# A change to a kernel

A Trainium2 kernel in Tile. Each change is traced through the code before it is run; then its result is given, and at the end why.

## The inputs

From the reference program:

~~~python
D_MODEL = 2048
BATCH = 1
SEQ = 256
DEPTH = 1
D_MIX = D_MODEL
D_LRU = D_MIX // 2
D_RET = D_MIX - D_LRU
LRU_BLOCKS = 8
LRU_BLOCK_W = D_LRU // LRU_BLOCKS
CONV_W = 4
LRU_C = 8.0
RET_HEADS = 8
RET_HD = D_RET // RET_HEADS
CHUNK = 128
ROPE_BASE = 10000.0
D_FF = ((8 * D_MODEL + 3 * 256 - 1) // (3 * 256)) * 256
EPS = 1e-6
SPLITS = (D_LRU, 2 * D_LRU, 2 * D_LRU + D_RET, 2 * D_LRU + 2 * D_RET, 2 * D_LRU + 3 * D_RET)
D_IN = 2 * D_LRU + 4 * D_RET
kernel_name = "hymba_rglru_retention_hybrid"
_drawn_inputs = setup_inputs
def setup_inputs(seed: int = 0) -> dict:
    key = jax.random.key(seed)
    ks = jax.random.split(key, 20)
    f32 = jnp.float32
    def nrm(k, shape, scale):
        return jax.random.normal(k, shape, f32) * scale
    u = jax.random.uniform(ks[8], (DEPTH, D_LRU), f32, 0.9, 0.999)
    s = u ** (1.0 / LRU_C)
    lru_lambda = jnp.log(s) - jnp.log1p(-s)
    return {
        "x": nrm(ks[0], (BATCH, SEQ, D_MODEL), 1.0),
        "ln1_w": 1.0 + nrm(ks[1], (DEPTH, D_MODEL), 0.02),
        "w_in": nrm(ks[2], (DEPTH, D_MODEL, D_IN), D_MODEL ** -0.5),
        "conv_w": nrm(ks[3], (DEPTH, CONV_W, D_LRU), CONV_W ** -0.5),
        "conv_b": nrm(ks[4], (DEPTH, D_LRU), 0.01),
        "gate_a_w": nrm(ks[5], (DEPTH, LRU_BLOCKS, LRU_BLOCK_W, LRU_BLOCK_W), LRU_BLOCK_W ** -0.5),
        "gate_a_b": nrm(ks[6], (DEPTH, D_LRU), 0.01),
        "gate_x_w": nrm(ks[7], (DEPTH, LRU_BLOCKS, LRU_BLOCK_W, LRU_BLOCK_W), LRU_BLOCK_W ** -0.5),
        "gate_x_b": nrm(ks[9], (DEPTH, D_LRU), 0.01),
        "lru_lambda": lru_lambda,
        "ret_gn_w": 1.0 + nrm(ks[10], (DEPTH, D_RET), 0.02),
        "w_out": nrm(ks[11], (DEPTH, D_MIX, D_MODEL), D_MIX ** -0.5),
        "ln2_w": 1.0 + nrm(ks[12], (DEPTH, D_MODEL), 0.02),
        "w_ffn_gate": nrm(ks[13], (DEPTH, D_MODEL, D_FF), D_MODEL ** -0.5),
        "w_ffn_up": nrm(ks[14], (DEPTH, D_MODEL, D_FF), D_MODEL ** -0.5),
        "w_ffn_down": nrm(ks[15], (DEPTH, D_FF, D_MODEL), D_FF ** -0.5),
        "final_norm_w": 1.0 + nrm(ks[16], (D_MODEL,), 0.02),
    }
def setup_inputs(seed=0):
    import zlib
    import numpy as np
    out = dict(_drawn_inputs(seed))
    spreads = {}
    factors = {'ln1_w': 2.929,
     'conv_b': 9.048,
     'gate_a_b': 64.0,
     'gate_x_b': 64.0,
     'ret_gn_w': 6.952,
     'ln2_w': 4.275,
     'final_norm_w': 8.456}
    for name, (base, spread) in spreads.items():
        noise = np.random.default_rng([zlib.crc32(name.encode()), seed]).standard_normal(out[name].shape)
        drawn = base * np.exp(spread * noise) if base else spread * noise
        out[name] = __import__('jax').numpy.asarray(drawn.astype(out[name].dtype))
    for name, factor in factors.items():
        out[name] = (out[name] * factor).astype(out[name].dtype)
    return out
~~~

## The kernel

This version passes the check below. Parts that the changes do not touch are left out, as marked.

~~~python
import math
from contextlib import ExitStack
import concourse.bass as bass
import concourse.tile as tile
from concourse import mybir
from concourse._compat import with_exitstack
F32 = mybir.dt.float32
F32R = mybir.dt.float32r
AF = mybir.ActivationFunctionType
ALU = mybir.AluOpType
PSUM = bass.MemoryType.PSUM
P = 128
D = 2048
S = 256
KT = D // P
DFF = 5632
FT = DFF // P
NLRU = 8
NH = 8
EPS = 1e-6
TINY = 1e-30
C_LN1, C_LN2, C_CW, C_CB, C_BA, C_BX, C_LAM, C_GN = 0, 16, 32, 64, 72, 80, 88, 96
N_SMALL = 104
SUMMED = ((), (4, 5), (1, 2, 3)) + ((0, 1, 2, 3),) * 10
SUMMED_OUT, SUMMED_FFN = (4, 5), (0, 1, 2, 3)
PLAIN = ((4, 5, 6, 7, 0, 1, 2, 3),) * 2 + (tuple(range(8)),) * 11
STEPS = ("pppspppspp", "ppspdpspsdp", "pspsdpsdpsdp") + ("psdhsdhsdhsdhp",) * 9 + ("psdpsdpsddp",)
EARLY_DOWN = (0, 1, 2)
SUMMED_DOWN = (9, 12, 15, 17, 19), (5, 7, 9, 11, 13, 15, 17)
ORDER_DOWN = (3, 4, 0, 5, 6, 1, 7, 8, 2) + tuple(range(9, 22)), tuple(range(22))
@with_exitstack
def tile_hymba_layer(ctx: ExitStack, tc: tile.TileContext, A: dict, out: bass.AP):
    nc = tc.nc
    v, act, pool, pe = nc.vector, nc.scalar, nc.gpsimd, nc.tensor
    cpool = ctx.enter_context(tc.tile_pool(name="consts", bufs=1))
    apool = ctx.enter_context(tc.tile_pool(name="acts", bufs=60))
    edge = ctx.enter_context(tc.tile_pool(name="edge", bufs=1, side="right"))
    edge.tile([P, 24], F32, name="edge_pad")
    kept_stack = ctx.enter_context(ExitStack())
    xpool = kept_stack.enter_context(tc.tile_pool(name="resid", bufs=8, side="right"))
    rpool = ctx.enter_context(tc.tile_pool(name="raw", bufs=6))
    wpool = ctx.enter_context(tc.tile_pool(name="split", bufs=4))
    early = ctx.enter_context(ExitStack())
    epool = early.enter_context(tc.tile_pool(name="conv", bufs=2))
    tpool = early.enter_context(tc.tile_pool(name="tmp", bufs=6))
    late, resid = [], [xpool]
    more_raw, more_split, counts = [], [], [0, 0]
    pmm = ctx.enter_context(tc.tile_pool(name="pmm", bufs=4, space=PSUM))
    paux = ctx.enter_context(tc.tile_pool(name="paux", bufs=4, space=PSUM))
    counter = [0]
    def nm(s):
        counter[0] += 1
        return f"{s}_{counter[0]}"
    def act_tile(name, dt=F32):
        return apool.tile([P, 512], dt, tag="act", name=nm(name))
    def res_tile(name, dt=F32):
        return resid[0].tile([P, 512], dt, tag="xh", name=nm(name))
    def split_tiles():
        counts[0] += 1
        n = counts[0] % (4 + len(more_split))
        p = more_split[n - 4] if n >= 4 else wpool
        return [p.tile([P, 1024], F32R, tag=g, name=nm(g)) for g in ("wh", "wl")]
    def raw_tile():
        counts[1] += 1
        p = more_raw[0] if more_raw and counts[1] % 4 == 0 else rpool
        return p.tile([P, 1024], F32, tag="raw", name=nm("raw"))
    def late_tile(name, dt=F32):
        return late[0].tile([P, 512], dt, tag="late", name=nm(name))
    def tmp(name):
        return tpool.tile([P, S], F32, tag="tmp", name=nm(name))
    def bank(name):
        return pmm.tile([P, 512], F32, tag="mm", name=nm(name))
    def aux(name):
        return paux.tile([P, 512], F32, tag="aux", name=nm(name))
    xt = []
    for i in range(KT // 2):
        xt.append(xpool.tile([P, 512], F32, tag="xh", name=f"x_{i}"))
    small = cpool.tile([P, N_SMALL], F32, name="small")
    def xs(k):
        return xt[k // 2][:, (k % 2) * S : (k % 2) * S + S]
    ident = cpool.tile([P, P], F32, name="ident")
    ones = cpool.tile([P, P], F32, name="ones")
    eps_t = cpool.tile([P, 1], F32, name="eps_t")
    v.memset(ones, 1.0)
    v.memset(eps_t, EPS)
    warm = cpool.tile([P, 1], F32, name="warm")
    act.activation(out=warm, in_=eps_t, func=AF.Tanh)
    ps_warm = aux("warm")
    for _ in range(9):
        pe.matmul(ps_warm[:, :P], ones, ones, start=True, stop=True)
    def col(c):
        return small[:, c : c + 1]
    def split(dst_h, dst_l, src):
        act.copy(out=dst_h, in_=src)
        v.tensor_tensor(out=dst_l, in0=src, in1=dst_h.bitcast(F32), op=ALU.subtract)
    class Unit:
        n_loads = 2
        def __init__(self, src, pieces=1, before=None, after=None):
            self.src, self.pieces, self.before, self.after = src, pieces, before, after
            self.h, self.l = [], []
        def load(self, j):
            raw = raw_tile()
            h, l = split_tiles()
            n = 1024 // self.pieces
            for p in range(self.pieces):
                o = p * n
                nc.sync.dma_start(out=raw[:, o : o + n], in_=self.src[:, j * 1024 + o : j * 1024 + o + n])
                if self.before:
                    self.before(j * self.pieces + p)
            for p in range(self.pieces):
                o = p * n
                split(h[:, o : o + n], l[:, o : o + n], raw[:, o : o + n])
                if self.after:
                    self.after(j * self.pieces + p)
            self.h.append(h)
            self.l.append(l)
        def part(self, k, w, c0, cw):
            o = k * w + c0
            j, o = o // 1024, o % 1024
            return self.h[j][:, o : o + cw], self.l[j][:, o : o + cw]
    halfway = []
    program = []
    def mm_fm1(ps, wh, wl, hl, first, last):
        pe.matmul(ps, wh, hl[:, :S], start=first, stop=False)
        pe.matmul(ps, wh, hl[:, S:], start=False, stop=False)
        pe.matmul(ps, wl, hl[:, :S], start=False, stop=last)
    def mm_tm(ps, hl, t, wh, wl, first, last):
        if isinstance(hl, tuple):
            h, l, o = hl
            ah, al = h[:, o + t * P : o + t * P + P], l[:, o + t * P : o + t * P + P]
        else:
            ah, al = hl[:, t * P : t * P + P], hl[:, S + t * P : S + t * P + P]
        pe.matmul(ps, ah, wh, start=first, stop=False)
        pe.matmul(ps, ah, wl, start=False, stop=False)
        pe.matmul(ps, al, wh, start=False, stop=last)
    def halves(ps, dst):
        act.copy(out=dst, in_=ps[:, S : 2 * S])
        v.tensor_tensor(out=dst, in0=ps[:, :S], in1=dst, op=ALU.add)
    def fm_tile(unit, acts, order, post, room=bank):
        def run():
            ps = room("fm")
            for n in range(0, len(order), 2):
                if n == 8 and halfway:
                    halfway.pop()()
                two = [(*unit.part(k, P, 0, P), acts[k]) for k in order[n : n + 2]]
                for i, (wh, _, hl) in enumerate(two):
                    pe.matmul(ps, wh, hl, start=n + i == 0, stop=False)
                for i, (_, wl, hl) in enumerate(two):
                    pe.matmul(ps[:, :S], wl, hl[:, :S], start=False, stop=n + i == len(order) - 1)
            post(ps)
        program.append(([unit], run))
    def tm_block(units, acts, post, together=1, split=()):
        pieces = [(0, 0, 512)] + [(1, c0, cw) for c0, cw in split or [(0, 512)]]
        ps = {}
        def mm(unit, i, k, piece):
            t, c0, cw = piece
            wh, wl = unit.part(k, 512, c0, cw)
            first, last = i == 0 and k == 0, i == len(units) - 1 and k == 3
            mm_tm(ps[piece][:, c0 : c0 + cw], acts(4 * i + k), t, wh, wl, first, last)
        def chunk(first, group):
            def run():
# ... lines 162 to 177 left out
        for i in range(n):
            program.append(([units[i]], chunk(i, [units[i]])))
        program.append((units[n:], chunk(n, units[n:])))
    later = []
    def defer(steps, f):
        later.append([steps, f])
    def tick():
        due = []
        for e in later:
            e[0] -= 1
        due = [e for e in later if e[0] <= 0]
        for e in due:
            later.remove(e)
        for e in due:
            e[1]()
    def rsqrt_small(dst, var, scale, n):
        t0 = cpool.tile([P, n], F32, name=nm("rs0"))
        t1 = cpool.tile([P, n], F32, name=nm("rs1"))
        act.activation(out=t1, in_=var, func=AF.Sqrt, scale=scale, bias=eps_t)
        v.tensor_scalar(out=t0, in0=var, scalar1=scale, scalar2=EPS, op0=ALU.mult, op1=ALU.add)
        v.reciprocal(out=t1, in_=t1)
        v.tensor_tensor(out=t0, in0=t0, in1=t1, op=ALU.mult)
        v.tensor_tensor(out=t0, in0=t0, in1=t1, op=ALU.mult)
        v.tensor_scalar(out=t0, in0=t0, scalar1=-0.5, scalar2=1.5, op0=ALU.mult, op1=ALU.add)
        v.tensor_tensor(out=dst, in0=t0, in1=t1, op=ALU.mult)
    def rms_scale(sumsq, r_tok, r_bc, then=None):
        ps = aux("rms")
        for t in range(2):
            pe.matmul(ps[:, 2 * t : 2 * t + 2], sumsq[:, t * P : t * P + P], ones[:, 0:2], start=True, stop=True)
        rsqrt_small(r_tok, ps[:, 0:4:2], 1.0 / D, 2)
        dg = tmp("diag")
        for t in range(2):
            v.tensor_scalar(
                out=dg[:, t * P : t * P + P], in0=ident, scalar1=r_tok[:, t : t + 1], scalar2=None, op0=ALU.mult
            )
        def spread():
            ps2 = aux("rmsb")
            pe.matmul(ps2[:, :S], ones, dg, start=True, stop=True)
            act.copy(out=r_bc, in_=ps2[:, :S])
            if then:
                then()
        halfway.append(spread)
    r1_tok = cpool.tile([P, 2], F32, name="r1_tok")
    r1 = cpool.tile([P, S], F32, name="r1")
    r2_tok = cpool.tile([P, 2], F32, name="r2_tok")
    sumsq = cpool.tile([P, 512], F32, name="sumsq")
    u = [None] * KT
    def make_u(k):
        hl = act_tile("u", F32R)
        act.activation(out=hl[:, :S], in_=xs(k), func=AF.Copy, scale=col(C_LN1 + k))
        v.scalar_tensor_tensor(
            out=hl[:, S:], in0=xs(k), scalar=col(C_LN1 + k), in1=hl[:, :S].bitcast(F32),
            op0=ALU.mult, op1=ALU.subtract,
        )
        u[k] = hl
    def squares():
        for i in range(KT // 2):
            sq = act_tile("sq") if i else sumsq
            act.activation(out=sq, in_=xt[i], func=AF.Square)
            if i:
                pool.tensor_tensor(out=sumsq, in0=sumsq, in1=sq, op=ALU.add)
        pool.tensor_tensor(out=sumsq[:, :S], in0=sumsq[:, :S], in1=sumsq[:, S:], op=ALU.add)
    gw = [None] * 4
    c2 = cpool.tile([P, NLRU], F32, name="c2")
    xcs = [None] * NLRU
    xc = [None] * 4
    tt = [None] * 4
    iu = [None] * 4
    hs = [None] * 4
    def pair(lst, n, name):
        if lst[n // 2] is None:
            lst[n // 2] = act_tile(name)
        return lst[n // 2][:, (n % 2) * S : (n % 2) * S + S]
    def load_gates():
        for i in range(4):
            raw = act_tile("gw")
            nc.sync.dma_start(out=raw, in_=A["gates"][i])
            gw[i] = (act_tile("gh", F32R), act_tile("gl", F32R))
            split(gw[i][0], gw[i][1], raw)
    def lru_decay():
        lam = small[:, C_LAM : C_LAM + NLRU]
        n8 = [P, NLRU]
        al, e, q, s, p = (cpool.tile(n8, F32, name=nm("lam")) for _ in range(5))
# ... lines 261 to 278 left out
    def lru_in(n, ps):
        xe = epool.tile([P, 260], F32, tag="xe", name=nm("xe"))
        pool.memset(xe[:, 0:3], 0.0)
        t = tmp("lx")
        halves(ps, t)
# ... lines 284 to 292 left out
    def lru_gate(n):
        c = pair(xc, n, "xc")
        ps = aux("gate")
        for g in range(2):
            wh, wl = (w[:, (n % 2) * 256 + g * P : (n % 2) * 256 + g * P + P] for w in gw[n // 2])
            mm_fm1(ps[:, g * S : g * S + S], wh, wl, xcs[n], True, True)
        r, i = tmp("r"), tmp("i")
        act.activation(out=r, in_=ps[:, :S], func=AF.Sigmoid, bias=col(C_BA + n))
# ... lines 301 to 303 left out
        v.tensor_scalar(out=t, in0=t, scalar1=TINY, scalar2=None, op0=ALU.max)
        pool.tensor_tensor(out=pair(iu, n, "iu"), in0=i, in1=c, op=ALU.mult)
    root = [None] * 4
    def lru_roots():
        for i in range(4):
            root[i] = act_tile("root")
            act.activation(out=root[i], in_=tt[i], func=AF.Sqrt)
    def lru_scan(n):
        t, s = pair(tt, n, "tt"), pair(root, n, "root")
        p, a, b = tmp("p"), tmp("a"), tmp("b")
        v.scalar_tensor_tensor(out=p, in0=t, scalar=1.0, in1=s, op0=ALU.add, op1=ALU.mult)
        v.reciprocal(out=p, in_=p)
        v.scalar_tensor_tensor(out=a, in0=t, scalar=1.0, in1=s, op0=ALU.subtract, op1=ALU.mult)
        v.scalar_tensor_tensor(out=a, in0=a, scalar=-1.0, in1=p, op0=ALU.mult, op1=ALU.mult)
        act.activation(out=b, in_=s, func=AF.Square)
        v.tensor_tensor(out=b, in0=b, in1=t, op=ALU.add)
        v.tensor_tensor(out=b, in0=b, in1=p, op=ALU.mult)
        v.tensor_tensor(out=b, in0=b, in1=pair(iu, n, "iu"), op=ALU.mult)
        v.tensor_tensor_scan(out=pair(hs, n, "hs"), data0=a, data1=b, initial=0.0, op0=ALU.mult, op1=ALU.add)
    y, yf = [None] * (KT // 2), [None] * (KT // 2)
    def y_half(k):
        if k % 2 == 0:
            yf[k // 2] = act_tile("yf")
        return yf[k // 2][:, (k % 2) * S : (k % 2) * S + S]
    def y_done(k):
        if k % 2:
            y[k // 2] = Left(yf[k // 2], k // 2 in SUMMED_OUT)
    def lru_out(n, ps):
        g, q = tmp("g"), tmp("q")
        halves(ps, g)
        v.tensor_tensor(out=g, in0=g, in1=r1, op=ALU.mult)
        act.activation(out=q, in_=g, func=AF.Square, scale=math.sqrt(0.044715))
        v.scalar_tensor_tensor(out=q, in0=q, scalar=1.0, in1=g, op0=ALU.add, op1=ALU.mult)
        act.activation(out=q, in_=q, func=AF.Tanh, scale=math.sqrt(2.0 / math.pi))
        v.scalar_tensor_tensor(out=g, in0=q, scalar=1.0, in1=g, op0=ALU.add, op1=ALU.mult)
        v.scalar_tensor_tensor(
            out=y_half(n), in0=g, scalar=0.5, in1=pair(hs, n, "hs"), op0=ALU.mult, op1=ALU.mult
        )
        y_done(n)
        cb, t = divmod(n, 2)
        htok[cb, t] = res_tile("htok")
        nc.sync.dma_start(out=htok[cb, t], in_=A["x_tok"][t * P : t * P + P, cb * 512 : cb * 512 + 512])
    trig = [None]
    cr = cpool.tile([P, S], F32, name="cr")
    sr = cpool.tile([P, S], F32, name="sr")
    decay = [None] * NH
    qk = {}
    vv = [None] * 4
    sg = [None] * 4
    oo = [None] * 4
    def load_ret():
        for h in range(NH):
            decay[h] = act_tile("decay")
            pool.dma_start(out=decay[h][:, :384], in_=A["decay"][h])
    def rope_tables():
        pool.tensor_tensor(out=cr, in0=trig[0][:, :S], in1=r1, op=ALU.mult)
        pool.tensor_tensor(out=sr, in0=trig[0][:, S:], in1=r1, op=ALU.mult)
    half = {}
    def qk_half(which, j, e, ps):
        t = tmp("qk")
        halves(ps, t)
        half[(which, j, e)] = t
        if e == 1:
            a, b = half.pop((which, j, 0)), t
            o = act_tile("rope")
            m, n = tmp("m"), tmp("n")
            pool.tensor_tensor(out=m, in0=b, in1=sr, op=ALU.mult)
            pool.tensor_tensor(out=n, in0=a, in1=sr, op=ALU.mult)
            v.tensor_tensor(out=a, in0=a, in1=cr, op=ALU.mult)
            v.tensor_tensor(out=b, in0=b, in1=cr, op=ALU.mult)
            for g in range(2):
                rows, cs = slice(64 * g, 64 * g + 64), slice(S * g, S * g + S)
# ... lines 376 to 378 left out
    def v_out(c, t, ps):
        vv[2 * t + c] = act_tile("v")
        act.activation(out=vv[2 * t + c], in_=ps, func=AF.Copy, scale=r1_tok[:, t : t + 1])
    def rg_out(c, t, ps):
        g, s = act_tile("rg"), act_tile("sg")
        act.activation(out=g, in_=ps, func=AF.Copy, scale=r1_tok[:, t : t + 1])
        act.activation(out=s, in_=g, func=AF.Tanh, scale=0.5)
        v.scalar_tensor_tensor(out=s, in0=s, scalar=1.0, in1=g, op0=ALU.add, op1=ALU.mult)
        sg[2 * t + c] = s
    def head(h):
        cs = slice(S * (h % 2), S * (h % 2) + S)
        q, k = qk[("q", h // 2)][:, cs], qk[("k", h // 2)][:, cs]
        ps = aux("sc")
        pe.matmul(ps[:, 0:S], k[:, 0:P], q, start=True, stop=True)
        pe.matmul(ps[:, S : S + P], k[:, P:S], q[:, P:S], start=True, stop=True)
        sc = act_tile("sc")
        v.tensor_tensor(out=sc[:, :384], in0=ps[:, :384], in1=decay[h][:, :384], op=ALU.mult)
        def pv():
            c, o = h // 4, (h % 4) * P
            po = aux("pv")
            v0, v1 = vv[c][:, o : o + P], vv[2 + c][:, o : o + P]
            pe.matmul(po[:, 0:P], sc[:, 0:P], v0, start=True, stop=True)
            pe.matmul(po[:, P : 2 * P], sc[:, P : 2 * P], v0, start=True, stop=False)
            pe.matmul(po[:, P : 2 * P], sc[:, 2 * P : 3 * P], v1, start=False, stop=True)
            for t in range(2):
                if oo[2 * t + c] is None:
                    oo[2 * t + c] = act_tile("o")
                act.copy(out=oo[2 * t + c][:, o : o + P], in_=po[:, t * P : t * P + P])
                st = epool.tile([P, 6], F32, tag="st", name=nm("st"))
# ... lines 408 to 410 left out
    mv = cpool.tile([P, 16, 2], F32, name="mv")
    gr = cpool.tile([P, 16], F32, name="gr")
    gnh = cpool.tile([P, NH], F32, name="gnh")
    gm = cpool.tile([P, 16], F32, name="gm")
# ... lines 415 to 417 left out
        v.scalar_tensor_tensor(out=gm[:, ns], in0=mv[:, ns, 0], scalar=-1.0, in1=gr[:, ns], op0=ALU.mult, op1=ALU.mult)
        for t in range(2):
            o = oo[2 * t + c]
            for h in range(4):
                n = 8 * c + 4 * t + h
                oh = o[:, h * P : h * P + P]
                act.activation(out=oh, in_=oh, func=AF.Identity, scale=gr[:, n : n + 1], bias=gm[:, n : n + 1])
            v.tensor_tensor(out=o, in0=o, in1=sg[2 * t + c], op=ALU.mult)
        if c == 0:
            v.tensor_scalar(out=gnh, in0=small[:, C_GN : C_GN + NH], scalar1=0.5, scalar2=None, op0=ALU.mult)
    def ret_y(h):
        ps = aux("yt")
        for t in range(2):
            o = oo[2 * t + h // 4][:, (h % 4) * P : (h % 4) * P + P]
            pe.transpose(ps[:, t * P : t * P + P], o, ident)
        act.activation(out=y_half(NLRU + h), in_=ps[:, :S], func=AF.Copy, scale=gnh[:, h : h + 1])
        y_done(NLRU + h)
    hh = [None] * (KT // 2)
    htok = {}
    class Left:
        names = ("a11", "a21", "a12", "a22", "s1", "s2", "s3", "s4")
        def __init__(self, f, sums):
            self.h, self.l = [act_tile("ah", F32R)], [act_tile("al", F32R)]
            split(self.h[0], self.l[0], f)
            if sums:
                a11, a21, a12, a22 = (f[:, n * P : n * P + P] for n in range(4))
                g = act_tile("s")
                s1, s2, s3, s4 = (g[:, n * P : n * P + P] for n in range(4))
                v.tensor_tensor(out=s1, in0=a22, in1=a21, op=ALU.subtract)
                v.tensor_tensor(out=s2, in0=a11, in1=s1, op=ALU.add)
                v.tensor_tensor(out=s3, in0=a11, in1=a21, op=ALU.subtract)
                v.tensor_tensor(out=s4, in0=a12, in1=s2, op=ALU.subtract)
                self.h.append(act_tile("sh", F32R))
                self.l.append(act_tile("sl", F32R))
                split(self.h[1], self.l[1], g)
        def __getitem__(self, which):
            n = self.names.index(which)
            o = n % 4 * P
            return self.h[n // 4][:, o : o + P], self.l[n // 4][:, o : o + P]
    sq2 = cpool.tile([P, 2, 4], F32, name="sq2")
    v2 = cpool.tile([P, 2], F32, name="v2")
    turns = []
    kept = nc.dram_tensor("kept_rows", (4, 2, P, 512), F32, kind="Internal").ap()
    def out_post(d):
        def turn(p):
            pt, f = room(d)("ht"), act_tile("hf")
            for c in range(2):
                for t in range(2):
                    h = htok[p // 2, t][:, (p % 2) * S + c * P : (p % 2) * S + c * P + P]
                    pe.transpose(pt[:, c * S + t * P : c * S + t * P + P], h, ident)
            for c in range(2):
                cs = slice(c * S, c * S + S)
                act.activation(out=f[:, cs], in_=pt[:, cs], func=AF.Copy, scale=col(C_LN2 + 2 * p + c))
            hh[p] = Left(f, p in SUMMED_FFN)
        def post(c, ps):
            cb, t = 2 * d + int(c[2]) - 1, int(c[1]) - 1
            h = htok[cb, t]
            v.tensor_tensor(out=h, in0=ps, in1=h, op=ALU.add)
            act.activation(out=act_tile("junk"), in_=h, func=AF.Square, accum_out=sq2[:, t, cb : cb + 1])
            act.dma_start(out=kept[cb, t], in_=h)
            if t:
                turns.extend(lambda p=p: turn(p) for p in (2 * cb, 2 * cb + 1))
            if (cb, t) == (3, 1):
                v.tensor_reduce(out=v2, in_=sq2, axis=mybir.AxisListType.X, op=ALU.add)
                rsqrt_small(r2_tok, v2, 1.0 / D, 2)
        return post
    NB = DFF // 512
    ff = [None] * (FT // 2)
    class Quad:
        n_loads = 2
        def __init__(self, src, sums, before=None):
            self.src, self.sums, self.before = src, sums, before
            self.parts = {}
            self.apart = False
        def cut(self, names, raw):
            if self.apart:
                for n, name in enumerate(names):
                    self.parts[name] = act_tile("bh", F32R), act_tile("bl", F32R)
                    split(*self.parts[name], raw[:, n * 512 : n * 512 + 512])
                return
            h, l = split_tiles()
            split(h, l, raw)
            for n, name in enumerate(names):
                self.parts[name] = h[:, n * 512 : n * 512 + 512], l[:, n * 512 : n * 512 + 512]
        def load(self, half):
            r = raw_tile()
            nc.sync.dma_start(out=r, in_=self.src[:, half * 1024 : half * 1024 + 1024])
            if half == 0 and self.before:
                self.before()
            if not self.sums:
                self.cut(("b22", "b21") if half else ("b11", "b12"), r)
                return
            if half == 0:
                self.ra = r
                self.parts["b11"] = act_tile("bh", F32R), act_tile("bl", F32R)
                split(*self.parts["b11"], r[:, :512])
                return
            self.cut(("b22", "b21"), r)
            self.add(r)
            self.cut(("t1", "t3"), self.ra)
            self.cut(("t2", "t4"), r)
        def add(self, r):
            b11, b12, b22, b21 = self.ra[:, :512], self.ra[:, 512:], r[:, :512], r[:, 512:]
            for dst, a, b in ((b11, b11, b12), (b12, b12, b22), (b22, b11, b22), (b21, b22, b21)):
                v.tensor_tensor(out=dst, in0=a, in1=b, op=ALU.add)
    EIGHT = (
# ... lines 524 to 526 left out
    LAST = tuple(e for c in ("c11", "c21", "c12", "c22") for e in EIGHT if e[0] == c)
    SEVEN = (
# ... lines 529 to 531 left out
    DIRECT = ("c11", "a12", "b21"), ("c21", "a22", "t4"), ("c12", "s4", "b22")
    def room(m):
        return (aux, bank)[m % 2]
    def three(p, left, right, first, last, onto=False):
        (ah, al), (bh, bl) = left, right
        pe.matmul(p, ah, bh, start=first, stop=False, skip_group_check=onto)
        pe.matmul(p, ah, bl, start=False, stop=False, skip_group_check=onto)
        pe.matmul(p, al, bh, start=False, stop=last, skip_group_check=onto)
    def block(index, quads, lefts, post, ps, tail, early={}, ordered=False):
        n = len(quads) - 2
        todo = []
        for i, q in enumerate(quads[:n]):
            todo += [(i, *e, 0, 512) for e in (DIRECT if isinstance(q, Direct) else SEVEN if q.sums else EIGHT)]
        for c, c0, cw, *some in tail:
            four = [(n, c, a, b, c0, cw, i) for i in range(n, len(quads)) for o, a, b in EIGHT if o == c[:3]]
            todo += four[some[0] if some else slice(None)]
        firsts, lasts = {}, {}
        for m, (_, c, *_) in enumerate(todo):
            firsts.setdefault(c, m)
            lasts[c] = m
        closed = {c: max([firsts[c]] + [m for m, e in enumerate(todo) if e[:2] < (n,) and e[1] == c]) for c in early}
        at = [0]
        onto = {e[0] for e in EIGHT} if any(isinstance(q, Direct) for q in quads) else ()
        def step(i):
            def run():
                while at[0] < len(todo) and todo[at[0]][0] == i:
                    m, (_, c, a, b, c0, cw, *q) = at[0], todo[at[0]]
                    first = firsts[c] == m and c not in onto
                    if first:
                        ps[c] = room(index + (c[0] == "p" or len(c) > 3))(c)
                    q = q[0] if q else i
                    right = tuple(t[:, c0 : c0 + cw] for t in quads[q].parts[b])
                    p, shut = ps[c][:, c0 : c0 + cw], closed.get(c, len(todo))
                    three(p, lefts[quads[q].pair][a], right, first, m in (lasts[c], shut), m > shut or c in onto)
                    if shut == m:
                        early[c]()
# ... lines 568 to 571 left out
        for i in range(n):
            program.append(([quads[i]], step(i)))
            if i in hooks[ordered]:
                program.append(([], hooks[ordered][i]))
        def end():
            with tc.manual_schedule(engines={nc.tensor.engine}) if ordered else ExitStack():
                step(n)()
        program.append((quads[n:], end))
    class Shared(Quad):
        hl = None, None
        def load(self, half):
            r = raw_tile()
            nc.sync.dma_start(out=r, in_=self.src[:, half * 1024 : half * 1024 + 1024])
            if half == 0 and self.before:
                self.before()
            h, l = self.hl
            if half == 0:
                self.ra = r
                h, l = self.hl = split_tiles()
                self.parts["b11"] = h[:, :512], l[:, :512]
                split(*self.parts["b11"], r[:, :512])
                return
            self.add(r)
            self.parts["t2"] = h[:, 512:], l[:, 512:]
            split(*self.parts["t2"], r[:, :512])
            self.cut(("t1", "t3"), self.ra)
            self.parts["t4"] = act_tile("t4h", F32R), act_tile("t4l", F32R)
            split(*self.parts["t4"], r[:, 512:])
    class Direct(Quad):
        n_loads = 1
        def __init__(self, shared):
            super().__init__(shared.src, True)
            self.shared = shared
        def load(self, half):
            r = raw_tile()
            nc.sync.dma_start(out=r, in_=self.src[:, 1024:2048])
            self.cut(("b22", "b21"), r)
            self.parts["t4"] = self.shared.parts["t4"]
    class HalfOf:
        n_loads = 1
        def __init__(self, quad, half):
            self.quad, self.half = quad, half
        def load(self, j):
            self.quad.load(self.half)
    class Block:
        def __init__(self, index, src, lefts, post, steps, summed, before=None):
            self.index, self.src, self.lefts, self.post, self.steps = index, src, lefts, post, steps
            self.summed = summed
            self.shared = [Shared(src(i), True, before and (lambda i=i: before(i))) for i in self.summed]
            self.ps = {}
        def share(self, m):
            left, right, last = self.lefts[self.summed[m]], self.shared[m].parts, m == len(self.summed) - 1
            ps = self.ps
            for c, a, b in (("c11", "a11", "b11"), ("c22", "s1", "t1"), ("c21", "s3", "t3"), ("c12", "s2", "t2")):
                if m == 0:
                    ps[c] = room(self.index)(c)
                three(ps[c], left[a], right[b], m == 0, last)
            if not last:
                return
# ... lines 631 to 637 left out
        def direct(self, m, quad):
            for c, a, b in DIRECT:
                three(self.ps[c], self.lefts[self.summed[m]][a], quad.parts[b], False, False, True)
        def plain(self, i, quad, first, last, some=slice(None)):
            ps, onto, seen = self.ps, bool(self.summed), set()
            for n, (c, a, b) in enumerate((LAST if last else EIGHT)[some]):
                if first and n == 4:
                    while turns:
                        turns.pop(0)()
                start = c not in ps
                if start:
                    ps[c] = room(self.index)(c)
                stop = last and c in seen
                three(ps[c], self.lefts[i][a], quad.parts[b], start, stop, onto)
                seen.add(c)
                if stop:
                    self.post(c, ps[c])
        def put(self, after):
            plain = [i for i in PLAIN[self.index] if i not in self.summed]
            for k, kind in enumerate(self.steps):
                if kind == "p":
                    i, n = plain.pop(0), len(plain)
                    quad = Quad(self.src(i), False)
                    run = lambda i=i, quad=quad, k=k, n=n: self.plain(i, quad, k == 0, n == 0)
                elif kind == "h":
                    at = self.steps[:k].count("h") % 2
                    if not at:
                        i = plain.pop(0)
                        whole = Quad(self.src(i), False)
                    quad = HalfOf(whole, at)
                    some = slice(4 * at, 4 * at + 4)
                    run = lambda i=i, quad=whole, some=some: self.plain(i, quad, False, False, some)
                elif kind == "d":
                    m = self.steps[:k].count("d")
                    quad = Direct(self.shared[m])
                    run = lambda m=m, quad=quad: self.direct(m, quad)
                else:
                    m = self.steps[:k].count("s")
                    quad = after.shared[m]
                    run = lambda m=m: after.share(m)
                program.append(([quad], run))
    def ffn_post(j):
        gated = [None, None]
        def turn(b):
            pt = room(j)("ft")
            for c in range(2):
                for t, g in enumerate(gated):
                    o = c * S + t * P
                    pe.transpose(pt[:, o : o + P], g[:, (2 * b + c) * P : (2 * b + c) * P + P], ident)
            ff[2 * j + b] = act_tile("ff")
            act.copy(out=ff[2 * j + b], in_=pt)
        def post(c, ps):
            t = int(c[1]) - 1
            r = r2_tok[:, t : t + 1]
            if c[2] == "1":
                gated[t] = act_tile("gated")
                act.activation(out=gated[t], in_=ps, func=AF.Silu, scale=r)
                return
            v.scalar_tensor_tensor(out=gated[t], in0=ps, scalar=r, in1=gated[t], op0=ALU.mult, op1=ALU.mult)
            if t:
                for b in range(2):
                    if j < NB - 1:
                        turns.append(lambda b=b: turn(b))
                    else:
                        defer(2, lambda b=b: turn(b))
        return post
    fw = [None] * 4
    def load_fw():
        for c in range(4):
            fw[c] = late_tile("fw")
            pool.dma_start(out=fw[c], in_=A["final_norm_w"][c * 512 : c * 512 + 512].partition_broadcast(P))
    ssq = cpool.tile([P, 2, 5], F32, name="ssq")
    pre = cpool.tile([P, 2], F32, name="pre")
    m3 = cpool.tile([P, 2], F32, name="m3")
    r3 = cpool.tile([P, 2], F32, name="r3")
    rw3 = cpool.tile([P, 2], F32, name="rw3")
    dl = [None] * (FT // 2)
    def make_left(p):
        if dl[p] is None:
            dl[p] = Left(ff[p], p in EARLY_DOWN + SUMMED_DOWN[0] + SUMMED_DOWN[1])
    def down_block(d, ahead):
        ps = {} if d else ahead.ps
        def tile_of(c):
            return 2 * d + int(c[2]) - 1, int(c[1]) - 1
        def into(c, a, b=None, op=ALU.add):
            h = htok[tile_of(c)]
            t = a
            if b is not None:
                t = act_tile("part")
                v.tensor_tensor(out=t, in0=a, in1=b, op=ALU.subtract)
            v.tensor_tensor(out=h, in0=h, in1=t, op=op)
            return t
        def post(c):
            if c == "p1":
                ps["a1"] = act_tile("part")
                act.copy(out=ps["a1"], in_=ps[c])
                into("c11", ps["a1"])
            elif c == "p7":
                n = act_tile("n")
                v.tensor_tensor(out=n, in0=ps["p6"], in1=ps["a1"], op=ALU.subtract)
                into("c12", n, ps["p5"])
                m = into("c21", n, ps["p7"], ALU.subtract)
                into("c22", m, ps["p5"])
            elif c[0] == "c":
                cb, t = tile_of(c)
                if d and c[:3] == "c22":
                    c0 = S * (c == "c22b")
                    down_post(cb, t, c0, S, ps[c][:, c0 : c0 + S])
                else:
                    h = htok[cb, t]
                    v.tensor_tensor(out=h, in0=ps[c], in1=h, op=ALU.add)
                    down_post(cb, t, 0, 512)
        n = FT // 2
        quads = []
        for i in ORDER_DOWN[d]:
            if d == 0 and i in EARLY_DOWN:
                quads.append(Direct(ahead.shared[EARLY_DOWN.index(i)]))
            else:
                quads.append(Quad(A["w_down"][d * n + i], i in SUMMED_DOWN[d], lambda i=i: make_left(i)))
            quads[-1].pair = i
        if d:
            quads[-1].apart = quads[-2].apart = True
        tail = [("c11", 0, 512), ("c12", 0, 512), ("c21", 0, 512)]
        def half_over():
            h = htok[3, 1][:, S:]
            act.copy(out=h, in_=ps["c22"][:, S:])
            v.tensor_tensor(out=ps["c22b"][:, S:], in0=ps["c22b"][:, S:], in1=h, op=ALU.add)
        early = {}
        if d:
            early["c22"] = lambda: v.tensor_tensor(out=ps["c22"], in0=ps["c22"], in1=htok[3, 1], op=ALU.add)
            early["c22b"] = half_over
            tail[:0] = [("c22b", S, S, slice(0, 1))]
            tail += [("c22", 0, S), ("c22b", S, S, slice(1, 4))]
        else:
            tail.append(("c22", 0, 512))
        block(NB + 2 + d, quads, dl, post, ps, tail, early=early, ordered=d == 1)
    def down_post(cb, t, c0, cw, src=None):
        h = htok[(cb, t)][:, c0 : c0 + cw]
        src = h if src is None else src
        f = None if cb < 2 else fw[cb][:, c0 : c0 + cw]
        n = cb + (c0 > 0)
        j = act_tile("junk")
        act.activation(out=j[:, :cw], in_=src, func=AF.Square, accum_out=ssq[:, t, n : n + 1])
        p = pre[:, t : t + 1]
        if cb < 3:
            if cb < 2:
                defer(13 + 2 * cb + t, lambda: v.tensor_tensor(out=h, in0=h, in1=fw[cb], op=ALU.mult))
                return
            pool.tensor_tensor(out=h, in0=h, in1=f, op=ALU.mult)
# ... lines 787 to 817 left out
    def load_x(k):
        if k == 0:
            nc.sync.dma_start(out=small, in_=A["small"])
        if k < 2:
            nc.sync.dma_start(out=xt[0][:, k * S : k * S + S], in_=A["x"][0][:, k * S : k * S + S])
        elif k % 2 == 0:
            nc.sync.dma_start(out=xt[k // 2], in_=A["x"][k // 2])
# ... lines 825 to 827 left out
    def v0_out(t, ps, c0, cw):
        vv[2 * t] = act_tile("v")
        act.copy(out=vv[2 * t], in_=ps)
        if t == 0:
            return
        nc.sync.dma_start(out=ident, in_=A["ident"])
        squares()
        defer(2, load_gates)
        defer(3, lambda: halfway.append(lambda: rms_scale(sumsq[:, :S], r1_tok, r1, then)))
    def then():
        for t in range(2):
            pool.tensor_scalar(out=vv[2 * t], in0=vv[2 * t], scalar1=r1_tok[:, t : t + 1], scalar2=None, op0=ALU.mult)
        defer(2, lru_decay)
        trig[0] = act_tile("trig")
        nc.sync.dma_start(out=trig[0], in_=A["trig"])
    tm_block(v0, lambda k: u[k], v0_out)
    for n in range(NLRU):
        def post(ps, n=n):
            defer(max(1, 4 - n), lambda: lru_in(n, ps))
            defer(max(9, 12 - n), lambda: lru_gate(n))
            if n == NLRU - 1:
                defer(10, lru_roots)
                for m in range(NLRU):
                    defer((12, 15, 18, 20, 22, 24, 26, 28)[m], lambda m=m: lru_scan(m))
        fm_tile(Unit(A["w_lx"][n]), u, range(KT), post, room=aux if n in (2, 3, 6, 7) else bank)
    first = [True]
    for which in ("k", "q"):
        for j in range(4):
            for e in range(2):
                def post(ps, which=which, j=j, e=e):
                    if first[0]:
                        rope_tables()
                        first[0] = False
                    if (which, j, e) == ("q", 1, 0):
                        load_ret()
                    qk_half(which, j, e, ps)
# ... lines 864 to 866 left out
        def post(t, ps, c0, cw, c=c):
            rg_out(c, t, ps)
            if t == 1:
                defer(2, lambda: group_norm(c))
                for h in range(4):
                    defer(4 + h // 2, lambda h=h: ret_y(4 * c + h))
        tm_block([Unit(A["w_rg"][4 * c + i]) for i in range(4)], lambda k: u[k], post)
    head_at = len(program) - 8
    for n in range(NLRU):
        fm_tile(Unit(A["w_lg"][n]), u, range(KT), lambda ps, n=n: lru_out(n, ps))
    near, far = ExitStack(), ExitStack()
    def near_begins():
        early.close()
        more_split.append(near.enter_context(tc.tile_pool(name="split_near", bufs=1, reuse_waits="tile")))
    def near_stops():
        more_split.clear()
    def near_ends():
        near.close()
        late.append(ctx.enter_context(tc.tile_pool(name="late", bufs=4, reuse_waits="tile")))
        load_fw()
    def far_begins():
        kept_stack.close()
        more_split.append(
            far.enter_context(tc.tile_pool(name="split_far", bufs=1, side="right", reuse_waits="tile"))
        )
        more_raw.append(
            far.enter_context(tc.tile_pool(name="raw_far", bufs=2, side="right", reuse_waits="tile"))
        )
    def far_stops():
        more_split.pop()
        more_raw.clear()
    def far_ends():
        far.close()
        resid[0] = ctx.enter_context(tc.tile_pool(name="resid_back", bufs=8, side="right", reuse_waits="tile"))
        for key in [(cb, t) for cb in range(4) for t in range(2)]:
            htok[key] = res_tile("htok")
            pool.dma_start(out=htok[key], in_=kept[key])
    hooks = {0: {9: far_stops, 12: far_ends}, 1: {5: near_stops, 8: near_ends}}
    blocks = [Block(d, lambda i, d=d: A["w_out"][8 * d + i], y, out_post(d), STEPS[d], SUMMED[d]) for d in range(2)]
    blocks += [
        Block(2 + j, lambda i, j=j: A["w_gu"][8 * j + i], hh, ffn_post(j), STEPS[2 + j], SUMMED[2 + j])
        for j in range(NB)
    ]
    down = Block(NB + 2, lambda i: A["w_down"][i], dl, None, "", EARLY_DOWN, make_left)
    for b, after in zip(blocks, blocks[1:] + [down]):
        if b.index == 0:
            program.append(([], near_begins))
        if b.index == 3:
            program.append(([], far_begins))
        b.put(after)
    for d in range(2):
        down_block(d, down)
    AHEAD = 3
    loads = [(un, j) for units, _ in program for un in units for j in range(un.n_loads)]
    done, need = 0, 0
    for step, (units, run) in enumerate(program):
        need += sum(un.n_loads for un in units)
        while done < min(len(loads), need + AHEAD):
            un, j = loads[done]
# ... lines 926 to 933 left out
def _fm(w, np):
    k, n = w.shape
    return w.reshape(k // P, P, n // P, P).transpose(2, 1, 0, 3).reshape(n // P, P, k)
def _tm(w, np):
    k, n = w.shape
    a = w.reshape(k // 512, 4, P, n // 512, 512).transpose(3, 0, 2, 1, 4)
    return a.reshape(n // 512 * (k // 512), P, 2048)
def _sides(w):
    k, n = w.shape
    a = w.reshape(k, n // 1024, 2, 512)
    return (a[:, :, e].reshape(k, n // 2) for e in range(2))
def _quads(left, right, np):
    k, n = left.shape
    a, b = (w.reshape(k // 256, 2, P, n // 512, 512).transpose(3, 0, 1, 2, 4) for w in (left, right))
    q = np.stack([a[:, :, 0], b[:, :, 0], b[:, :, 1], a[:, :, 1]], axis=3)
    return q.reshape(n // 512 * (k // 256), P, 2048)
def _rope_order(np):
    idx = []
    for j in range(NH // 2):
        for e in range(2):
            for h in (2 * j, 2 * j + 1):
                idx.extend(range(h * P + 64 * e, h * P + 64 * e + 64))
    return np.array(idx)
def kernel(**inputs):
# ... lines 958 to 965 left out
    def cols(a):
        return a.reshape(-1, P).T
# ... lines 968 to 1002 left out
    for name, a in arrays.items():
        a = np.ascontiguousarray(a)
        feed[f"in_{name}"] = a
        aps[name] = nc.dram_tensor(f"in_{name}", a.shape, mybir.dt.from_np(a.dtype), kind="ExternalInput").ap()
    out = nc.dram_tensor("out", (S, D), F32, kind="ExternalOutput").ap()
# ... lines 1008 to 1012 left out
~~~

## The check

Each version is built for the chip and then run in the instruction-level simulator with its race detector on. The run must end, and the outputs must be finite and agree with the reference within bounds. A version can fail by a data race, a semaphore race, a deadlock, NaN or inf, wrong values, a read of memory that it has not written, or a refusal by the build. The simulator fills memory that was never written with NaN and refuses most reads of bytes that still belong to an earlier tile. Tile gives a tile its slot at its first write; tiles of one tag take their slots in the order in which the code first writes them, while other ready work may be reordered; a deadlock over slots is found when the kernel is built.

## Change 1, to the kernel above

~~~diff
--- before.py
+++ after.py
@@ -21,19 +21,20 @@
 TINY = 1e-30
 C_LN1, C_LN2, C_CW, C_CB, C_BA, C_BX, C_LAM, C_GN = 0, 16, 32, 64, 72, 80, 88, 96
 N_SMALL = 104
-SUMMED = ((), (4, 5), (1, 2, 3)) + ((0, 1, 2, 3),) * 10
-SUMMED_OUT, SUMMED_FFN = (4, 5), (0, 1, 2, 3)
+SUMMED = ((), (4, 5, 6, 7), (2, 3)) + ((0, 1, 2, 3),) * 10
+SUMMED_OUT, SUMMED_FFN = (4, 5, 6, 7), (0, 1, 2, 3)
 PLAIN = ((4, 5, 6, 7, 0, 1, 2, 3),) * 2 + (tuple(range(8)),) * 11
-STEPS = ("pppspppspp", "ppspdpspsdp", "pspsdpsdpsdp") + ("psdhsdhsdhsdhp",) * 9 + ("psdpsdpsddp",)
+STEPS = ("ppspspspsppp", "psdpsdpddp", "pdpsdpspspsp") + ("psdhsdhsdhsdhp",) * 9 + ("psdpsdpsddp",)
 EARLY_DOWN = (0, 1, 2)
-SUMMED_DOWN = (9, 12, 15, 17, 19), (5, 7, 9, 11, 13, 15, 17)
-ORDER_DOWN = (3, 4, 0, 5, 6, 1, 7, 8, 2) + tuple(range(9, 22)), tuple(range(22))
+SUMMED_DOWN = (9, 12, 15, 17, 19), (5, 7, 9, 11, 12, 13, 15, 17, 19)
+ORDER_DOWN = (3, 4, 0, 5, 6, 1, 7, 8, 2) + tuple(range(9, 22)), (0, 12, 1, 19, 2, 5, 3, 7, 4, 9, 6, 11, 8, 13, 10, 15, 14, 17, 16, 18, 20, 21)
+BESIDE = (12, 19)
 @with_exitstack
 def tile_hymba_layer(ctx: ExitStack, tc: tile.TileContext, A: dict, out: bass.AP):
     nc = tc.nc
     v, act, pool, pe = nc.vector, nc.scalar, nc.gpsimd, nc.tensor
     cpool = ctx.enter_context(tc.tile_pool(name="consts", bufs=1))
-    apool = ctx.enter_context(tc.tile_pool(name="acts", bufs=60))
+    apool = ctx.enter_context(tc.tile_pool(name="acts", bufs=62))
     edge = ctx.enter_context(tc.tile_pool(name="edge", bufs=1, side="right"))
     edge.tile([P, 24], F32, name="edge_pad")
     kept_stack = ctx.enter_context(ExitStack())
@@ -44,7 +45,7 @@
     epool = early.enter_context(tc.tile_pool(name="conv", bufs=2))
     tpool = early.enter_context(tc.tile_pool(name="tmp", bufs=6))
     late, resid = [], [xpool]
-    more_raw, more_split, counts = [], [], [0, 0]
+    more_raw, more_split, counts = [], [], [0]
     pmm = ctx.enter_context(tc.tile_pool(name="pmm", bufs=4, space=PSUM))
     paux = ctx.enter_context(tc.tile_pool(name="paux", bufs=4, space=PSUM))
     counter = [0]
@@ -60,9 +61,8 @@
         n = counts[0] % (4 + len(more_split))
         p = more_split[n - 4] if n >= 4 else wpool
         return [p.tile([P, 1024], F32R, tag=g, name=nm(g)) for g in ("wh", "wl")]
-    def raw_tile():
-        counts[1] += 1
-        p = more_raw[0] if more_raw and counts[1] % 4 == 0 else rpool
+    def raw_tile(brief=False):
+        p = more_raw[0] if more_raw and brief else rpool
         return p.tile([P, 1024], F32, tag="raw", name=nm("raw"))
     def late_tile(name, dt=F32):
         return late[0].tile([P, 512], dt, tag="late", name=nm(name))
@@ -220,7 +220,7 @@
     r1_tok = cpool.tile([P, 2], F32, name="r1_tok")
     r1 = cpool.tile([P, S], F32, name="r1")
     r2_tok = cpool.tile([P, 2], F32, name="r2_tok")
-    sumsq = cpool.tile([P, 512], F32, name="sumsq")
+    sumsq = act_tile("sumsq")
     u = [None] * KT
     def make_u(k):
         hl = act_tile("u", F32R)
@@ -344,8 +344,8 @@
         htok[cb, t] = res_tile("htok")
         nc.sync.dma_start(out=htok[cb, t], in_=A["x_tok"][t * P : t * P + P, cb * 512 : cb * 512 + 512])
     trig = [None]
-    cr = cpool.tile([P, S], F32, name="cr")
-    sr = cpool.tile([P, S], F32, name="sr")
+    turned = act_tile("turned")
+    cr, sr = turned[:, :S], turned[:, S:]
     decay = [None] * NH
     qk = {}
     vv = [None] * 4
@@ -436,7 +436,7 @@
     htok = {}
     class Left:
         names = ("a11", "a21", "a12", "a22", "s1", "s2", "s3", "s4")
-        def __init__(self, f, sums):
+        def __init__(self, f, sums, place=act_tile):
             self.h, self.l = [act_tile("ah", F32R)], [act_tile("al", F32R)]
             split(self.h[0], self.l[0], f)
             if sums:
@@ -447,8 +447,8 @@
                 v.tensor_tensor(out=s2, in0=a11, in1=s1, op=ALU.add)
                 v.tensor_tensor(out=s3, in0=a11, in1=a21, op=ALU.subtract)
                 v.tensor_tensor(out=s4, in0=a12, in1=s2, op=ALU.subtract)
-                self.h.append(act_tile("sh", F32R))
-                self.l.append(act_tile("sl", F32R))
+                self.h.append(place("sh", F32R))
+                self.l.append(place("sl", F32R))
                 split(self.h[1], self.l[1], g)
         def __getitem__(self, which):
             n = self.names.index(which)
@@ -603,7 +603,7 @@
             super().__init__(shared.src, True)
             self.shared = shared
         def load(self, half):
-            r = raw_tile()
+            r = raw_tile(True)
             nc.sync.dma_start(out=r, in_=self.src[:, 1024:2048])
             self.cut(("b22", "b21"), r)
             self.parts["t4"] = self.shared.parts["t4"]
@@ -714,7 +714,8 @@
     dl = [None] * (FT // 2)
     def make_left(p):
         if dl[p] is None:
-            dl[p] = Left(ff[p], p in EARLY_DOWN + SUMMED_DOWN[0] + SUMMED_DOWN[1])
+            place = sum_tile if p in BESIDE else act_tile
+            dl[p] = Left(ff[p], p in EARLY_DOWN + SUMMED_DOWN[0] + SUMMED_DOWN[1], place)
     def down_block(d, ahead):
         ps = {} if d else ahead.ps
         def tile_of(c):
@@ -895,13 +896,24 @@
     def far_stops():
         more_split.pop()
         more_raw.clear()
+    beside, sums_kept = ExitStack(), []
+    def sum_tile(name, dt):
+        return sums_kept[0].tile([P, 512], dt, tag="sum", name=nm(name))
+    def rows_back(d):
+        resid[0] = ctx.enter_context(tc.tile_pool(name=f"resid_{d}", bufs=4, side="right", reuse_waits="tile"))
+        for key in [(cb, t) for cb in (2 * d, 2 * d + 1) for t in range(2)]:
+            htok[key] = res_tile("htok")
+            pool.dma_start(out=htok[key], in_=kept[key])
     def far_ends():
         far.close()
-        resid[0] = ctx.enter_context(tc.tile_pool(name="resid_back", bufs=8, side="right", reuse_waits="tile"))
-        for key in [(cb, t) for cb in range(4) for t in range(2)]:
-            htok[key] = res_tile("htok")
-            pool.dma_start(out=htok[key], in_=kept[key])
-    hooks = {0: {9: far_stops, 12: far_ends}, 1: {5: near_stops, 8: near_ends}}
+        rows_back(0)
+        sums_kept.append(
+            beside.enter_context(tc.tile_pool(name="sums", bufs=4, side="right", reuse_waits="tile"))
+        )
+    def sums_end():
+        beside.close()
+        rows_back(1)
+    hooks = {0: {6: far_stops, 9: far_ends}, 1: {5: near_stops, 8: near_ends, 7: sums_end}}
     blocks = [Block(d, lambda i, d=d: A["w_out"][8 * d + i], y, out_post(d), STEPS[d], SUMMED[d]) for d in range(2)]
     blocks += [
         Block(2 + j, lambda i, j=j: A["w_gu"][8 * j + i], hh, ffn_post(j), STEPS[2 + j], SUMMED[2 + j])
~~~

### Trace

1. The hunks, in order.
 - Constants: `SUMMED`, `SUMMED_OUT`, `STEPS`, `SUMMED_DOWN[1]` and `ORDER_DOWN[1]` change. `BESIDE = (12, 19)` is new. `acts` goes from 60 to 62 slots of tag "act".
 - `counts` loses its raw counter, and `raw_tile(brief)` takes `more_raw[0]` only when asked.
 - `sumsq` moves from `consts` to an act tile. `cr, sr` become the halves of one act tile, `turned`.
 - `Left` takes `place` for its "sh"/"sl" tiles.
 - `Direct.load` calls `raw_tile(True)`. `make_left` picks `sum_tile` for 12 and 19.
 - `far_ends` now makes `resid_0` (4 tiles) and `sums` (4 tiles). `sums_end` closes `sums` and makes `resid_1` (4). The hooks become 6, 9 and 5, 8, 7.

2. Do the `STEPS` strings match the lists they pop?
 - Block 0, "ppspspspsppp": 8 p, 4 s. `plain` has 8 entries and `SUMMED[1]` has 4.
 - Block 1, "psdpsdpddp": 4 p (8 minus 4 leaves 0..3), 2 s for `SUMMED[2] = (2, 3)`, 4 d for its own four.
 - Block 2, "pdpsdpspspsp": 6 p (0,1,4,5,6,7), 2 d, 4 s for `SUMMED[3]`.
 Every list is emptied exactly and the last step of each is "p", which closes the group.

3. Do the lefts exist before use, with sums? Block 0 first uses y[4], y[5], and its shares use y[4..7] at steps 2, 4, 6, 8. `SUMMED_OUT` names all four, so "s1".."s4" exist. `ret_y` for c=1 is deferred 4 or 5 ticks and eight `w_lg` entries follow. Block 1's first share needs hh[2], at step 1. These come from `turns`, emptied in step 0 by `if first and n == 4`. Block 2's first plain is hh[0], and hh[4..7] are made inside it. All precede their reads.

4. PSUM. Block 0 holds four `aux` banks; its share at step 2 opens four `bank` tiles for index 1, free once the `lru_out` posts have read them. In block 1 the turns of d=0 use `aux` before the share for block 2 opens four there, and block 0's groups have been read by `post` by then. Each wait points to earlier work.

5. The moved tiles. `sumsq` is first written by `Square` into it at i=0 of `squares`, before any `pool.tensor_tensor` reads it. `turned` is first written in `rope_tables`, by GpSimd in SBUF, both halves before `qk_half` reads them. A slot comes at the first write, so the early `act_tile` calls hold nothing.

6. Space. `consts` loses 2048 + 1024 + 1024 = 4096 bytes per partition; `acts` gains 2 × 2048 = 4096. On the right side, far needs 8192 + 8192 = 16384; `resid_0` plus `sums` need 8192 + 8192; `resid_1` replaces `sums` byte for byte. Net growth is zero.

7. Does any far tile get allocated late or read after `far.close()`? `ORDER_DOWN[0]` positions 6, 7, 8 are 7, 8 and Direct 2. At position 6 the loads reach 3 ahead: two for position 7 and one for position 8. `far_stops` follows, so later loads avoid far. Position 8 reads its tiles before hook 9. `more_split.pop()` removes far, since near was appended first. `raw_far` is used by Direct alone and read by the load's own `split`.

8. Does `sums_kept[0]` exist when `make_left(12)` runs? Position 12 is quad 12. At step 9 the loads reach position 11 half 0. Hook 9 is the next program entry. At step 10 the loads reach position 12 half 0, which calls `make_left(12)`. The list is filled. 12 and 19 need two tiles each, 4 in all, matching bufs=4.

9. When are those sums last read? In `ORDER_DOWN[1]`, 12 is at position 1 and 19 at position 3. `sums_end` runs after position 7. `sums` is then the top of the right-side stack, so it closes in order, and `resid_1` waits by tile.

10. Could htok[2,·] or htok[3,·] be touched in d=1 before hook 7, through the closed `resid` pool? The p groups end with the last summed quad, 17, at position 17. `early["c22"]` closes at the last c22 entry below n=20. The "c22b" entries are in the tail. All come after hook 7. The d=0 rows are back at hook 9, and its p groups end at position 19. The order closes this.

11. Does the new hook upset `defer(13 + 2 * cb + t, ...)`, which reads `fw[cb]` late? From the end of d=0, entries up to hook 8 are nine steps and three hooks, 12 in all. If the tail entry itself ticks, count 13 falls at hook 8's entry. The loop's tick line is left out. If the tick follows `run`, `load_fw` is already done. If it precedes `run`, the tail's tick came before the defer, so count 13 falls at position 9. Either way `fw` is set. The margin is gone: one more entry before hook 8 would break it.

12. Does d=1 run out of act slots? At the end of d=0 the lefts hold 22 × 2 = 44, and sums for 5, 7, 9, 11, 13, 15, 17 hold 14: 58. The sums of 12 and 19 are beside. The load ahead reaches position 1 of d=1, quad 12, half 0, whose "b11" takes 2: 60. Two slots stay for "junk". Slightly earlier, at position 19, the count is 58 plus quad 19's "b11" (2), 60; making dl[21] touches 61 while ff[21] lives. "a1" and "n" fit in two slots, and "a1" frees before the next "part". After position 0, dl[0] frees 2 before quad 19's "b11". The count falls from there, and the "apart" tiles come last.

13. Is the split pool enough for the alternating order? A summed quad makes three `cut` calls, a plain one two, and no two summed quads are adjacent. With four or five slots, each new tile waits only for tiles of earlier steps, which TensorE has what it needs to finish. Raw tiles now stay in six slots outside Direct; at most `ra` and `r` are held.

14. Do d=1's p banks open too early? With NB = 11, d=0's c tiles are in `bank`, and d=1's p tiles too, now from position 1 rather than 5. They wait for d=0's c tiles to be read by `h = ps + h`, which rests on earlier matmuls. Lines 568 to 571 of `step` are left out. On the printed lines this costs only waiting time.

15. Weighing. Index lists, lifetimes, space and slot counts all close. The riskiest new access is the "sh"/"sl" write for 12 in `sums`, closed by hook 9 preceding the load at step 10; next is the act count at 62. The extra summed products stay split in hi/lo parts, so rounding should grow little. The forecast is a pass, with slot exhaustion as the main residual risk.

Verdict before the run: it passes the check (chance of passing: 82 in 100).

### Result

The version passed the check.

## Why change 1 passed

A near version deadlocked:

~~~text
DeadlockException: Deadlock detected!
Tile wh_925_4534 (needed by I-4536, InstTensorCopy from kernel.py::93) is waiting for a slot of tag 'wh' of pool 'split_near' (bufs=1); all of that tag's slots are held by wh_920_4485.
Tile wh_969_4726 (needed by I-4728, InstTensorCopy from kernel.py::93) is waiting for a slot of tag 'wh' of pool 'split' (bufs=4); all of that tag's slots are held by wh_940_4594, wh_947_4622, wh_961_4689, wh_966_4708.
Tile wh_980_4775 (needed by I-4777, InstTensorCopy from kernel.py::93) is waiting for a slot of tag 'wh' of pool 'split_far' (bufs=1); all of that tag's slots are held by wh_958_4665.
[cut]
~~~

From that version to this one (the hunks that bear on the fault; 7 others are left out):

~~~diff
--- before.py
+++ after.py
@@ -22,11 +22,12 @@
 C_LN1, C_LN2, C_CW, C_CB, C_BA, C_BX, C_LAM, C_GN = 0, 16, 32, 64, 72, 80, 88, 96
 N_SMALL = 104
-SUMMED = ((), (4, 5), (2, 3)) + ((0, 1, 2, 3),) * 10
-SUMMED_OUT, SUMMED_FFN = (4, 5), (0, 1, 2, 3)
+SUMMED = ((), (4, 5, 6, 7), (2, 3)) + ((0, 1, 2, 3),) * 10
+SUMMED_OUT, SUMMED_FFN = (4, 5, 6, 7), (0, 1, 2, 3)
 PLAIN = ((4, 5, 6, 7, 0, 1, 2, 3),) * 2 + (tuple(range(8)),) * 11
-STEPS = ("pppspppspp", "ppspdpsdpp", "pspdpsdpspsp") + ("psdhsdhsdhsdhp",) * 9 + ("psdpsdpsddp",)
+STEPS = ("ppspspspsppp", "psdpsdpddp", "pdpsdpspspsp") + ("psdhsdhsdhsdhp",) * 9 + ("psdpsdpsddp",)
 EARLY_DOWN = (0, 1, 2)
-SUMMED_DOWN = (9, 12, 15, 17, 19), (5, 7, 9, 11, 13, 15, 17)
-ORDER_DOWN = (3, 4, 0, 5, 6, 1, 7, 8, 2) + tuple(range(9, 22)), tuple(range(22))
+SUMMED_DOWN = (9, 12, 15, 17, 19), (5, 7, 9, 11, 12, 13, 15, 17, 19)
+ORDER_DOWN = (3, 4, 0, 5, 6, 1, 7, 8, 2) + tuple(range(9, 22)), (0, 12, 1, 19, 2, 5, 3, 7, 4, 9, 6, 11, 8, 13, 10, 15, 14, 17, 16, 18, 20, 21)
+BESIDE = (12, 19)
 @with_exitstack
 def tile_hymba_layer(ctx: ExitStack, tc: tile.TileContext, A: dict, out: bass.AP):
~~~

The place most likely to break is not the down phase but the moment when `far_begins` appends `split_far`. There `n = counts[0] % (4 + len(more_split))` changes from modulus 5 to 6, while one `Shared` is half loaded: its half 0 is loaded before that entry, its half 1 after it.

In the near version, the first `Shared` loaded by block 3's steps (`after.shared[0]`, which belongs to block 4) takes `wh_920` in half 0. The name gap fits: `wl`, then two `gated` names from the posts in block 2's last step, then `raw`, then `wh_925` for `("t1", "t3")`. Counting `split_tiles` calls, with 48 `Unit`s (some of their lines are left out), gives 96 + 63 = 159. 159 % 5 = 4 and 160 % 6 = 4, so both calls fall on the single slot of `split_near`.

`share` reads t1 and t3 before t2, and t2 lies in `wh_920`. That tile cannot be freed until `wh_925` is written, and `wh_925` waits for its slot. The two other waits likely follow from this one.

With the new `SUMMED` and `STEPS`, the count there is 96 + 65 = 161: 161 % 5 = 1 and 162 % 6 = 0, both in `split` with four slots. The original count, 160, gives 0 and then 5. The message states the rule: a tile waits for a slot of its tag. The collision comes from the code.

On a chip. No chip run of this version is shown, and a pass in the simulator leaves that open.

The trace in hindsight. Steps 2, 6, 8 and 12 recount correctly (8 + 4 steps, 4096 bytes, 4 sums, 58 to 61 slots). The gap is in step 13, the only one on split slots. It treats the down order alone and rests on "each new tile waits only for tiles of earlier steps". The modulus switch at `far_begins`, moved by the new `SUMMED` and `STEPS`, was not tested; the near run shows a tile waiting there on a tile of its own `Shared`. So the pass was forecast without closing the real risk.

The result settles the slot margin of step 12 at build, and the doubts of steps 11 and 14, which rested on left-out lines.

To carry over. When a change alters how many tiles are taken from a rotation whose modulus changes midway, compute the counter on both sides of each change. Check that two tiles of one tag which one step needs together do not land in the same single-slot pool.
